# A change to a kernel

A Trainium2 kernel in Tile. Each change is traced through the code before it is run; then its result is given, and at the end why.

## The inputs

From the reference program:

~~~python
D_MODEL = 1024
BATCH = 1
SEQ = 1024
DEPTH = 1
MEM_LEN = 256
CHUNK = 128
SG_GROUPS = 8
SG_GROUP_DIM = 64
SG_WIDTH = SG_GROUPS * SG_GROUP_DIM
MLA_HEADS = 8
MLA_NOPE = 64
MLA_ROPE = 32
MLA_V = 64
MLA_QK = MLA_NOPE + MLA_ROPE
MLA_Q_RANK = 384
MLA_KV_RANK = 256
MLA_WIDTH = MLA_HEADS * MLA_V
MEM_HEADS = 4
MEM_HEAD_DIM = 128
MEM_WIDTH = MEM_HEADS * MEM_HEAD_DIM
N_BRANCH = 3
D_FF = 2816
ROPE_BASE = 10000.0
EPS = 1e-6
Q_BLOCK = 128
NEG = -1e30
COL_U = 0
COL_V = COL_U + SG_WIDTH
COL_CQ = COL_V + SG_WIDTH
COL_CKV = COL_CQ + MLA_Q_RANK
COL_KR = COL_CKV + MLA_KV_RANK
COL_QM = COL_KR + MLA_ROPE
COL_GATE = COL_QM + MEM_WIDTH
IN_COLS = COL_GATE + N_BRANCH * D_MODEL
kernel_name = "hybrid_gated_sgu_mla_memxattn_macaron"
_drawn_inputs = setup_inputs
def setup_inputs(seed: int = 0) -> dict:
    key = jax.random.key(seed)
    ks = iter(jax.random.split(key, 40))
    def nrm(shape, scale):
        return jax.random.normal(next(ks), shape, jnp.float32) * scale
    def gain(n):
        return 1.0 + nrm((DEPTH, n), 0.05)
    L = DEPTH
    d = D_MODEL
    x = nrm((BATCH, SEQ, d), 1.0)
    mem = nrm((BATCH, MEM_LEN, d), 1.0)
    offset = jax.random.randint(next(ks), (BATCH, 1), 0, 1024, dtype=jnp.int32)
    positions = offset + jnp.arange(SEQ, dtype=jnp.int32)[None, :]
    return {
        "x": x,
        "mem": mem,
        "positions": positions,
        "ffn1_norm": gain(d),
        "ffn1_w_gu": nrm((L, d, 2 * D_FF), d ** -0.5),
        "ffn1_w_down": nrm((L, D_FF, d), D_FF ** -0.5),
        "mix_norm": gain(d),
        "w_in": nrm((L, d, IN_COLS), d ** -0.5),
        "b_gate": nrm((L, N_BRANCH * d), 0.02),
        "sg_ln_g": gain(SG_WIDTH),
        "sg_ln_b": nrm((L, SG_WIDTH), 0.02),
        "sg_w": nrm((L, SG_GROUPS, CHUNK, CHUNK), 0.5 * CHUNK ** -0.5),
        "sg_b": 1.0 + nrm((L, SG_GROUPS, CHUNK), 0.1),
        "mla_cq_norm": gain(MLA_Q_RANK),
        "mla_w_uq": nrm((L, MLA_Q_RANK, MLA_HEADS * MLA_QK), MLA_Q_RANK ** -0.5),
        "mla_ckv_norm": gain(MLA_KV_RANK),
        "mla_w_ukv": nrm((L, MLA_KV_RANK, MLA_HEADS * (MLA_NOPE + MLA_V)), MLA_KV_RANK ** -0.5),
        "mla_q_norm": gain(MLA_QK),
        "mla_k_norm": gain(MLA_QK),
        "mem_norm": gain(d),
        "mem_w_kv": nrm((L, d, 2 * MEM_WIDTH), d ** -0.5),
        "mem_q_norm": gain(MEM_HEAD_DIM),
        "mem_k_norm": gain(MEM_HEAD_DIM),
        "w_branch_a": nrm((L, SG_WIDTH, d), SG_WIDTH ** -0.5),
        "w_branch_b": nrm((L, MLA_WIDTH, d), MLA_WIDTH ** -0.5),
        "w_branch_c": nrm((L, MEM_WIDTH, d), MEM_WIDTH ** -0.5),
        "w_out": nrm((L, d, d), d ** -0.5),
        "ffn2_norm": gain(d),
        "ffn2_w_gu": nrm((L, d, 2 * D_FF), d ** -0.5),
        "ffn2_w_down": nrm((L, D_FF, d), D_FF ** -0.5),
    }
def setup_inputs(seed=0):
    import zlib
    import numpy as np
    out = dict(_drawn_inputs(seed))
    spreads = {}
    factors = {'ffn1_norm': 2.752,
     'b_gate': 8.0,
     'sg_ln_g': 53.845,
     'sg_ln_b': 200.0,
     'mla_cq_norm': 8.0,
     'mla_ckv_norm': 8.0,
     'mla_q_norm': 8.0,
     'mla_k_norm': 8.0,
     'mem_norm': 8.0,
     'mem_q_norm': 8.0,
     'mem_k_norm': 8.0,
     'ffn2_norm': 3.354,
     'sg_b': 8.0}
    for name, (base, spread) in spreads.items():
        noise = np.random.default_rng([zlib.crc32(name.encode()), seed]).standard_normal(out[name].shape)
        drawn = base * np.exp(spread * noise) if base else spread * noise
        out[name] = __import__('jax').numpy.asarray(drawn.astype(out[name].dtype))
    for name, factor in factors.items():
        out[name] = (out[name] * factor).astype(out[name].dtype)
    return out
~~~

## The kernel

This version passes the check below. Parts that the changes do not touch are left out, as marked.

~~~python
from contextlib import ExitStack, nullcontext
import concourse.bass as bass
import concourse.tile as tile
from concourse import mybir
from concourse._compat import with_exitstack
from concourse.masks import make_identity
F32 = mybir.dt.float32
F32R = mybir.dt.float32r
BF16 = mybir.dt.bfloat16
I32 = mybir.dt.int32
ACT = mybir.ActivationFunctionType
ALU = mybir.AluOpType
AXX = mybir.AxisListType.X
P = 128
D = 1024
# ... lines 16 to 35 left out
class Kernel:
# ... lines 37 to 41 left out
        self.hp = pool("hp", 16)
        self.xp = pool("xp", 10)
        self.wp = pool("wp")
# ... lines 45 to 48 left out
        return self.hp.tile([P, 2, 512], dt, name="h4", tag="h", bufs=16)
# ... lines 50 to 52 left out
    def x4(self, dt=F32):
        return self.xp.tile([P, 2, 512], dt, name="x4", tag="x", bufs=10)
    def split_pair(self, room=None):
        return tuple((room or self.x4)(F32R).rearrange("p a w -> p (a w)") for _ in range(2))
    def raw(self):
        return self.wp.tile([P, D], F32, name="raw", tag="raw", bufs=3)
    def wide(self, tag):
        return self.wp.tile([P, D], F32R, name=tag, tag=tag, bufs=5)
    def row(self):
        return self.tp.tile([P, 512], F32, name="t", tag="t", bufs=6)
    def fetch(self, src, rooms=()):
        n, width = src.shape[1:]
        per, rooms = D // width, list(rooms)
        for k0 in range(0, n, per):
            m = min(per, n - k0)
            raw = rooms.pop(0)().rearrange("p a w -> p (a w)") if rooms else self.raw()
            raw = raw[:, :m * width]
            self.nc.sync.dma_start(raw, src[:, k0:k0 + m, :].rearrange("p k w -> p (k w)"))
            yield m, width, raw
    def load(self, src, tiles=None, **kw):
        return self.convert(self.fetch(src), tiles, **kw)
    def convert(self, fetched, tiles=None, pool=()):
        out, at = [], 0
        for m, width, raw in fetched:
# ... lines 77 to 190 left out
    def rope_tables(self, rope_g, pos_i, inv):
# ... lines 192 to 208 left out
        def rnd(dst, src, unit):
            v.tensor_scalar(dst, src, MAGIC * unit, MAGIC * unit, op0=ALU.add, op1=ALU.subtract)
# ... lines 211 to 224 left out
        for key, unit in (("h", 2**22), ("m", 2**11), ("i", 1)):
            c = Fraction(unit) / (2 * pi)
# ... lines 227 to 229 left out
            pieces.append((t[key], [float(x / unit) for x in (hi, mid, c - hi - mid)]))
# ... lines 231 to 276 left out
    def norm_feed(self, acc, x, w, eng=None, late=False):
        sq = self.row()[:, :w]
        i = self.nc.scalar.activation(sq, x, ACT.Square)
        if late:
# ... lines 281 to 285 left out
    def token_sums(self, acc, late=False, bank=None):
        n = acc.shape[-1] // P
        b = (bank or self.bank)()[:, :n]
        for t in range(n):
            i = self.nc.tensor.matmul(
                b[:, t:t + 1], acc[:, t * P:(t + 1) * P], self.ones, start=True, stop=True)
            if late and t == 0:
                self.after(i, self.last)
        return b
    def norm_scale(self, r, late=False, bank=None):
        n = r.shape[-1]
        b = (bank or self.bank)()
        for t in range(n):
            i = self.nc.tensor.transpose(
                b[:, t * P:(t + 1) * P], r[:, t:t + 1].to_broadcast([P, P]), self.ident)
            if late and t == 0:
# ... lines 302 to 528 left out
    def mem_kv(self, p, filler):
# ... lines 530 to 532 left out
        with tc.tile_pool(name="memkv", bufs=1) as q:
# ... lines 534 to 539 left out
            for c in range(DT):
                acc = self.norm_feed(acc, x[:, c], ML, late=c == 0)
            next(filler)
            r = self.rms(self.token_sums(acc, late=True), ML // P, D)
            next(filler)
            scale = self.norm_scale(r, late=True)
# ... lines 546 to 566 left out
    def mem_attention(self, h, kt, vv, filler):
        nc, a, tc = self.nc, self.a, self.tc
        scale = MD ** -0.5
        with tc.tile_pool(name="mematt", bufs=1) as p:
# ... lines 571 to 605 left out
            def turn(i):
# ... lines 607 to 613 left out
            def value(i):
                pt = st.pop(i)
# ... lines 616 to 633 left out
            turn(0)
# ... lines 635 to 637 left out
            turn(1)
# ... lines 639 to 642 left out
            turn(2)
            fill(1)
            value(2)
            turn(3)
# ... lines 647 to 656 left out
    def attention(self):
# ... lines 658 to 670 left out
        with tc.tile_pool(name="att", bufs=1) as p:
# ... lines 672 to 717 left out
            def turn(h, j):
# ... lines 719 to 737 left out
            def value(h, j):
                o = self.bank()[:, :2 * P]
                pts = st.pop((h, j))
# ... lines 741 to 772 left out
            for n in range(len(steps) + 2):
# ... lines 774 to 780 left out
                if 0 <= n - 1 < len(steps):
                    turn(*steps[n - 1])
# ... lines 783 to 787 left out
        dt = lambda shape, n: self.dram.tile(shape, F32, name=n)
        self.vd = dt([P, NT, H * VD], "vd")
        self.qd = dt([H // 2, P, NT, 2 * QK], "qd")
        self.kd = dt([H // 2, P, NT, 2 * QK], "kd")
        md, mc = dt([DT, 2, P, 512], "md"), dt([DT, 2, P, 512], "mc")
        pairs = lambda n: [tuple(x[:, i] for x in norm.op[n][p]) for p in range(2) for i in range(2)]
        h = [pairs("b12") + pairs("b22"), pairs("b11") + pairs("b21")]
        with tc.tile_pool(name="lt", bufs=1) as self.lp:
            self.latent_gains(self.lp)
            self.qkv(*self.latent(h))
        ya = self.sgu(h)
        def sink_a(d, f, sig, ps):
            nc.vector.tensor_tensor(sig, sig, ps, op=ALU.mult)
            nc.sync.dma_start(md[d, f], sig)
        def sink_c(d, f, sig, ps):
            m = self.row()
            nc.sync.dma_start(m, md[d, f])
            nc.vector.tensor_tensor(sig, sig, ps, op=ALU.mult)
            nc.gpsimd.tensor_tensor(sig, sig, m, op=ALU.add)
            nc.sync.dma_start(mc[d, f], sig)
        branch_a = self.branches(0, ya, sink_a)
        with tc.tile_pool(name="mem", bufs=1) as p:
            kv = self.mem_kv(p, branch_a)
            yc = self.mem_attention(h, *kv, branch_a)
        for _ in self.branches(2, yc, sink_c):
            pass
        yb = self.attention()
        merged = [self.hrows() for _ in range(2)]
        for d in range(DT):
            wb = self.load(a["w_branch"][1, d])
            for f in range(2):
                sig, m = self.row(), self.row()
                nc.sync.dma_start(sig, self.sig[DT + d][:, f])
                nc.sync.dma_start(m, mc[d, f])
                b = self.bank()
                self.branch(b, wb, yb, f)
                nc.vector.tensor_tensor(sig, sig, b, op=ALU.mult)
                nc.gpsimd.tensor_tensor(sig, sig, m, op=ALU.add)
                self.split(*merged[f][d], sig)
        return merged
    def project(self, merged, norm, sink):
        nc, a = self.nc, self.a
        tasks = []
        for half in range(2):
            for c in range(DT):
                w = self.load(a["w_out"][c])
                b = self.bank()
                for k in range(DT):
                    self.mm3(b, w[k], merged[half][k], k == 0, k == DT - 1)
                x = norm.x(half, c)
                nc.vector.tensor_tensor(x, x, b, op=ALU.add)
                norm.feed(half, c)
                sink(half, c)
                if tasks:
                    tasks.pop(0)()
            tasks = norm.first() if half == 0 else tasks
        for t in tasks:
            t()
    def store(self, rows, half, c):
        cols = slice(half * 512, half * 512 + 512)
        n = 1 if half == 1 and c >= DT - 2 else 2
        if n == 1 or c % 2:
            self.nc.sync.dma_start(
                self.out[c - n + 1:c + 1, :, cols].rearrange("c p t -> p c t"),
                rows.t[half, c // 2][:, c % 2 - n + 1:c % 2 + 1])
    def run(self):
        nc, tc, a = self.nc, self.tc, self.a
        x1d, x2d = (self.dram.tile([2, DT // 2, P, 2, 512], F32, name=n) for n in ("x1d", "x2d"))
        def from_input(rows, half, p):
            cols = slice(half * 512, half * 512 + 512)
            nc.sync.dma_start(
                rows.take(half, p), a["x"][2 * p:2 * p + 2, :, cols].rearrange("c p t -> p c t"))
        def keep(dst, rows, half, c):
            if c % 2:
                nc.sync.dma_start(dst[half, c // 2], rows.t[half, c // 2])
        with tc.tile_pool(name="f1", bufs=1) as fp, self.banks("f1ps") as self.pm:
            self.constants()
            g_ffn1 = self.const.tile([P, DT], F32, name="g_ffn1")
            norm = OpNorm(self, Rows(self), lambda: g_ffn1, True)
            ffn = SwiGLU(self, a["ffn1_w_gu"], a["ffn1_w_down"], fp, norm, 1)
# ... lines 868 to 874 stand in the diff
            norm = OpNorm(self, rows, lambda: self.g_mix)
            gates = Gates(self, a["w_gate"], fp, norm)
            r0 = self.const.tile([P, 4], F32, name="r0")
            first = norm.first()
            first[1] = lambda: (nc.vector.tensor_copy(r0, norm.r[0]), norm.turn(0))
            def sink(half, c):
                norm.feed(half, c)
                keep(x1d, rows, half, c)
            ffn.down(
                rows, lambda half, p: from_input(rows, half, p), sink,
                gates.schedule(first), late)
            gates.run(x1d, r0)
            self.sig = gates.z
        with self.banks("mixps") as self.pm:
            merged = self.mixer(norm)
        with tc.tile_pool(name="f2", bufs=1) as fp, self.banks("f2ps") as self.pm:
            rows = Rows(self)
            for half in range(2):
                for p in range(DT // 2):
                    nc.sync.dma_start(rows.take(half, p), x1d[half, p])
            norm = OpNorm(self, rows, lambda: self.g_ffn2)
            ffn = SwiGLU(self, a["ffn2_w_gu"], a["ffn2_w_down"], fp, norm, 2)
            for f in range(2):
                ffn.fetch(f, [ffn.w4] * 4)
            ffn.fetch(2, [ffn.w4, self.x4] * 2)
            self.project(merged, norm, lambda half, c: keep(x2d, norm.t, half, c))
            E = mybir.EngineType
            with tc.manual_schedule(engines={E.PE, E.DVE, E.Activation}):
                t1 = [ffn.w4] * 3 + [self.x4]
                ffn.units(
                    (0, 1), extra=2, kinds=(self.single, self.single, self.bank, self.bank, self.bank),
                    late=1, turn=2, rooms=lambda dt: t1.pop(0)(dt))
            ffn.spill(0, self.x4)
            ffn.up(3)
            rows = Rows(self)
            ffn.down(
                rows, lambda half, p: nc.sync.dma_start(rows.take(half, p), x2d[half, p]),
                lambda half, c: self.store(rows, half, c))
class Rows:
    def __init__(self, k):
        self.k, self.t = k, {}
    def take(self, half, p):
        self.t[half, p] = t = self.k.x4()
        return t
    def __call__(self, half, c):
        return self.t[half, c // 2][:, c % 2]
class OpNorm:
    def __init__(self, k, rows, gain, scaled=False):
        self.k, self.x, self.t, self.gain, self.scaled = k, rows, rows, gain, scaled
        self.acc, self.r, self.s, self.op = {}, {}, {}, {}
    def feed(self, half, c):
        self.acc[half] = self.k.norm_feed(self.acc.get(half), self.x(half, c), 512)
    def sums(self, half):
        k = self.k
        self.r[half] = k.rms(k.token_sums(self.acc.pop(half), late=k.last is not None), 4, D)
    def turn(self, half):
        k = self.k
        self.s[half] = k.norm_scale(self.r[half], late=k.last is not None)
    def norm(self, half, p):
        t, s, v = self.t.t[half, p], self.s[half], self.k.nc.vector
        if self.scaled:
            v.tensor_tensor(t, t, s.unsqueeze(1).to_broadcast([P, 2, 512]), op=ALU.mult)
            return t
        for k in range(2):
            c = 2 * p + k
            v.scalar_tensor_tensor(
                t[:, k], in0=t[:, k], scalar=self.gain()[:, c:c + 1], in1=s, op0=ALU.mult, op1=ALU.mult)
        return t
    def put(self, name, p, src, room=None):
        k = self.k
        hi, lo = ((room or k.h4)(F32R) for _ in range(2))
        k.split(hi, lo, src)
        self.op.setdefault(name, {})[p] = (hi, lo)
    def first(self):
        return [lambda: self.sums(0), lambda: self.turn(0), lambda: self.part(0), lambda: self.part(1)]
    def part(self, p):
        for piece in self.pieces(p):
            piece()
    def pieces(self, p):
        t, v = self.t.t, self.k.nc.vector
# ... lines 955 to 965 left out
    def t1(self, p):
# ... lines 967 to 971 left out
        self.k.nc.vector.tensor_tensor(t, t, self.t.t[1, p], op=ALU.subtract)
        return t
class Seven:
    def __init__(self, k, w, pool, norm):
        self.k, self.nc, self.norm, self.w, self.pool = k, k.nc, norm, w, pool
        self.quad, self.mark, self.summed = {}, None, set()
    def w4(self, dt=F32):
        return self.pool.tile([P, 2, 512], dt, name="w4", tag="w4", bufs=11)
    def raw(self):
        return self.k.raw().rearrange("p (a w) -> p a w", a=2)
    def fetch(self, f, rooms=None):
        t = [room() for room in rooms or [self.k.x4] * 4]
        for p in range(2):
            self.nc.sync.dma_start(t[p], self.w[f][:, 2 * p:2 * p + 2])
        self.quad[f] = t
    def sums(self, f):
        (a1, a2, sa, sb), v = self.quad[f], self.nc.vector
        a11, a12, a22, a21 = a1[:, 0], a1[:, 1], a2[:, 0], a2[:, 1]
        s2, s1, s3, s4 = sa[:, 0], sa[:, 1], sb[:, 0], sb[:, 1]
        if f in self.summed:
            return
        self.summed.add(f)
        i = v.tensor_tensor(s3, a11, a21, op=ALU.subtract)
        if self.mark is not None:
            self.k.after(i, self.mark)
        v.tensor_tensor(s2, a22, s3, op=ALU.subtract)
        v.tensor_tensor(s4, a12, s2, op=ALU.subtract)
        v.tensor_tensor(s1, a21, a22, op=ALU.add)
    def weights(self, f, part):
        k = self.k
        a1, a2, sa, sb = self.quad[f]
        src, names = {
            "a": (a1, ("a11", "a12")), "s": (sa, ("s2", "s1")), "t": (sb, ("s3", "s4")),
            "l": (a2[:, :1], ("a22",))}[part]
        n = len(names)
        hi, lo = (k.wide(x).rearrange("p (a w) -> p a w", a=2)[:, :n] for x in ("whi", "wlo"))
        k.split(hi, lo, src)
        return {x: (hi[:, i], lo[:, i]) for i, x in enumerate(names)}
    def product(self, out, w, name, op, first=True):
        for j in range(4):
            m = tuple(x[:, j % 2] for x in self.norm.op[op][j // 2])
            s = tuple(x[:, j * P:(j + 1) * P] for x in w[name])
            self.k.mm3(out, s, m, first and j == 0, j == 3, skip_group_check=True)
    def add(self, out, x, y):
        return self.nc.vector.tensor_tensor(out, x, y, op=ALU.add)
    def emit(self, *args):
        self.begin(*args)()
    def unit(self, f, after=False, begun=None):
        k, nc = self.k, self.nc
        if begun is None:
            self.sums(f)
            w = {}
            for p in "astl":
                w |= self.weights(f, p)
            del self.quad[f]
            a, x, y = (k.single(), k.single(), k.bank()) if after else (k.bank(), k.single(), k.single())
        else:
            x0, y, w, kind = begun
            a, x = kind(), kind()
            w |= self.weights(f, "l")
            del self.quad[f]
        self.product(a, w, "a11", "b11")
        p1 = k.row()
        nc.scalar.copy(p1, a)
        self.product(x, w, "s2", "t2")
        v1 = k.row()
        self.mark = self.add(v1, p1, x)
        self.product(a, w, "a12", "b21", False)
        self.emit(f, 0, 1, None, a)
        self.product(x, w, "s1", "t1", False)
        v2 = k.row()
        self.add(v2, p1, x)
        if begun is None:
            self.product(y, w, "s3", "t3")
            self.emit(f, 1, 0, v2, y)
            self.product(x, w, "s4", "b22", False)
            self.emit(f, 0, 0, p1, x)
            self.product(y, w, "a22", "t4", False)
        else:
            self.emit(f, 1, 0, v2, y)
# ... lines 1052 to 1060 stand in the diff
        f, g = fs
        us = (*fs, extra) if extra is not None else fs
        for u in us:
            if u not in w:
                self.sums(u)
                w[u] = self.weights(u, "t")
        def weigh(u, part):
            w[u] |= self.weights(u, part)
        n = 0
        for u in us:
            x[u], y[u] = (kinds[u]() for _ in range(2))
            for out, s, t in ((y[u], "s3", "t3"), (x[u], "s4", "b22")):
                self.product(out, w[u], s, t)
                if n == late and 1 not in norm.r:
                    norm.sums(1)
                    weigh(f, "a")
                    weigh(g, "a")
# ... lines 1078 to 1090 stand in the diff
            weigh(f, "a")
        norm.put("b11", 1, b11[1])
        if "a11" not in w[g]:
            weigh(g, "a")
        b21 = [norm.norm(1, 2 + p) for p in range(2)]
        put("b21", b21)
        for u in fs:
            a[u] = ka()
            self.product(a[u], w[u], "a11", "b11")
        def keep(u):
            p1[u] = k.row()
            nc.scalar.copy(p1[u], a[u])
        t2 = [norm.t2(p) for p in range(2)]
        keep(f)
        norm.put("t2", 0, t2[0], self.w4)
        keep(g)
        t1 = [norm.t1(0)]
# ... lines 1108 to 1114 stand in the diff
        weigh(g, "s")
        norm.put("t1", 0, t1[0], rooms or self.w4)
        self.emit(g, 0, 1, None, a[g])
        norm.put("t1", 1, t1[1], rooms or self.w4)
        for u in fs:
            z[u] = kz()
            self.product(z[u], w[u], "s2", "t2")
        t4 = []
        for p, u in enumerate(fs):
            v1[u] = k.row()
            self.add(v1[u], p1[u], z[u])
            self.product(z[u], w[u], "s1", "t1", False)
            t4.append(norm.t4(p))
            weigh(u, "l")
        norm.put("t4", 0, t4[0], k.x4)
        ends = []
        for p, u in enumerate(fs):
            v2 = p1[u]
            self.mark = self.add(v2, p1[u], z[u])
            ends.append(self.begin(u, 1, 0, v2, y[u]))
            if u == f:
                norm.put("t4", 1, t4[1], k.x4)
            self.product(y[u], w[u], "a22", "t4", False)
        if extra is not None:
            weigh(extra, "a")
        ends[0]()
        for u in fs:
            ends.append(self.begin(u, 0, 0, p1[u], x[u], p1[u]))
        if extra is not None:
            weigh(extra, "s")
        for end in ends[1:]:
            end()
        for u in fs:
            self.emit(u, 1, 1, v1[u], y[u])
            del self.quad[u]
        if extra is not None:
            self.unit(extra, begun=(x[extra], y[extra], w[extra], kz))
class Gates(Seven):
    def __init__(self, k, w, pool, norm):
        super().__init__(k, w, pool, norm)
        self.z = [k.dram.tile([P, 2, 512], F32, name=f"gate{i}") for i in range(3 * DT)]
        self.o = {}
    def schedule(self, first):
        x4, h4, raw = self.k.x4, self.k.h4, self.raw
        sums, turn = first[:2]
        r, b, t = zip(*(self.norm.pieces(p) for p in range(2)))
        return {
            (4, 0): [lambda: self.fetch(0, [h4, x4, raw, h4]), lambda: self.fetch(1, [h4, x4, raw, h4])],
            (4, 2): [lambda: self.sums(0)], (4, 3): [lambda: self.sums(1)],
            (5, 1): [sums], (5, 2): [turn], (5, 3): [r[0]], (5, 4): [b[0]],
            (6, 0): [lambda: self.fetch(2, [self.w4] * 4), t[0]], (6, 1): [r[1]], (6, 2): [lambda: self.sums(2)], (6, 3): [b[1]], (6, 4): [t[1]]}
    def begin(self, f, i, half, row, ps, into=None):
        k, n = self.k, 2 * f + i
        if n not in self.o:
            self.o[n] = [(self.raw if n != 3 else self.k.x4)(), 0]
        o = self.o[n]
        d = o[0][:, half]
        if row is not None:
            self.add(d, row, ps)
            ps = d
        def end():
            self.nc.scalar.activation(d, ps, ACT.Sigmoid, bias=k.b_gate[:, n:n + 1])
            o[1] += 1
            if o[1] == 2:
                self.nc.sync.dma_start(self.z[n], self.o.pop(n)[0])
        return end
    def run(self, x1d, r0):
        k, norm, x4, w4 = self.k, self.norm, self.k.x4, self.w4
        last = 3 * DT // 2 - 1
        E = mybir.EngineType
        with k.tc.manual_schedule(engines={E.PE, E.DVE, E.Activation}):
            self.units((0, 1), extra=2, kinds=(k.bank, k.single, k.single, k.bank, k.bank), late=1, turn=2)
        with k.tc.manual_schedule(engines={E.PE}):
            for f in range(3, last + 1):
                self.fetch(f, [x4] * 4 if f % 2 else [x4, w4, x4, w4])
                if f == last:
                    k.w_cq = list(k.fetch(k.a["w_cq"], [x4, x4]))
                    for p in range(2):
                        norm.t.t[0, p] = w4()
                        self.nc.sync.dma_start(norm.t.t[0, p], x1d[0, p])
# ... lines 1195 to 1197 left out
                self.unit(f)
            for p in range(2):
                norm.put("b12", p, norm.t.t[0, p])
class SwiGLU(Seven):
    KT = FT // 2
    def __init__(self, k, w_gu, w_down, pool, norm, n):
        super().__init__(k, w_gu, pool, norm)
        self.w_down, self.hid, self.sg = w_down, {}, {}
        self.td = {
            i: k.dram.tile([P, self.KT, 512], F32, name=f"td{i}_{n}")
            for i in ("b11", "b21", "b22", "t1", "t2", "t3", "t4")}
    def hidden(self, f):
        if f not in self.hid:
            self.hid[f] = self.raw()
        return self.hid[f]
    def gate(self, f, col, sg):
        h = self.hid[f][:, col]
        self.nc.vector.tensor_tensor(h, h, sg, op=ALU.mult)
    def begin(self, f, i, half, row, ps, into=None):
# ... lines 1217 to 1227 left out
        else:
            self.add(self.hidden(f)[:, 1 - half], row, ps)
            if half == 1:
                return lambda: self.gate(f, 0, self.sg.pop(f))
        return lambda: None
    def start(self, load_x, load_g):
        k, nc, norm, E = self.k, self.nc, self.norm, mybir.EngineType
        v = nc.vector
        bank = {0: [k.bank() for _ in range(2)], 1: [k.single() for _ in range(2)]}
        scale = {}
        def feed(half, c):
            norm.feed(half, c)
            x, g = norm.x(half, c), norm.gain()[:, c:c + 1]
            if half == 0:
                v.tensor_scalar(x, x, g, None, op0=ALU.mult)
            else:
                nc.scalar.activation(x, x, ACT.Copy, scale=g)
        def rows(half, cs):
            a1, a2 = self.quad[0]
            for c in cs:
                for b, t in zip(bank[half], ((a1, c // 4), (a2, 1 - c // 4))):
                    w = t[0][:, t[1], c % 4 * P:c % 4 * P + P]
                    k.last = nc.tensor.matmul(b, w, norm.x(half, c), start=c == 0, stop=c == DT - 1)
        def keep(half):
            if not half:
                scale[2] = self.w4()
            scale[half] = scale[2][:, half]
            nc.scalar.copy(scale[half], norm.s[half])
        def leave(half):
            if 0 not in self.hid:
                self.hidden(0)
            if not half:
                gate[2] = self.w4()
            gate[half] = gate[2][:, half]
            for d, x in zip((gate[half], self.hid[0][:, 1 - half]), bank[half]):
                nc.scalar.copy(d, x)
        def finish():
            for half in range(2):
                v.tensor_tensor(gate[half], gate[half], scale[half], op=ALU.mult)
                nc.scalar.activation(gate[half], gate[half], ACT.Silu)
            for half in range(2):
                h = self.hid[0][:, 1 - half]
                v.tensor_tensor(h, h, scale[half], op=ALU.mult)
            for half in range(2):
                self.gate(0, 1 - half, gate[half])
        gate, d = {}, []
        t = norm.t.t
        with k.tc.manual_schedule(engines={E.PE, E.DVE, E.Activation, E.SP}):
            load_x(0, 0)
            load_g()
            self.fetch(0, [self.w4] * 2)
            for p in range(1, 4):
                load_x(0, p)
            self.fetch(1, [self.w4] * 4)
            for p in range(4):
                load_x(1, p)
            self.fetch(2, [self.w4] * 4)
            for c in range(4):
                feed(0, c)
            rows(0, range(4))
            for c in range(4, DT):
                feed(0, c)
                if c % 2:
                    p = c // 2 - 2
                    d.append(k.x4())
                    v.tensor_tensor(d[p], t[0, 2 + p], t[0, p], op=ALU.subtract)
            norm.sums(0)
            self.sums(1)
            rows(0, (4, 5))
            norm.turn(0)
            rows(0, (6, 7))
            t[0, 0], t[0, 1] = d
            w = {}
            for c in range(4):
                feed(1, c)
            t3, b22 = norm.norm(0, 0), norm.norm(0, 2)
            rows(1, range(4))
            w[1] = self.weights(1, "t")
            for c in (4, 5):
                feed(1, c)
            norm.put("t3", 0, t3)
            norm.put("b22", 0, b22)
            t3, b22 = norm.norm(0, 1), norm.norm(0, 3)
            for c in (6, 7):
                feed(1, c)
            rows(1, (4, 5))
            norm.sums(1)
            norm.put("t3", 1, t3)
# ... lines 1316 to 1331 stand in the diff
        ta, tb = (room or self.raw)(), self.w4()
        b11, b12, b21, b22 = h1[:, 1], h1[:, 0], h2[:, 1], h2[:, 0]
        sub = lambda d, x, y: nc.gpsimd.tensor_tensor(d, x, y, op=ALU.subtract)
        t1, t2, t3, t4 = ta[:, 0], ta[:, 1], tb[:, 0], tb[:, 1]
        sub(t1, b12, b11)
        sub(t2, b22, t1)
        sub(t3, b22, b12)
        sub(t4, b21, t2)
        for n, t in (("b11", b11), ("b21", b21), ("b22", b22), ("t3", t3), ("t1", t1), ("t2", t2), ("t4", t4)):
            nc.sync.dma_start(self.td[n][:, j], t)
    def up(self, first):
        with self.k.tc.manual_schedule(engines={mybir.EngineType.PE}):
            for f in range(first, FT):
                if f not in self.quad:
                    self.fetch(f)
                self.unit(f, f == first)
                if f % 2 and f < FT - 1:
                    self.spill(f // 2)
    def down(self, rows, load, sink, tasks=(), aside=iter(()), ahead=3):
        k, nc, KT, x = self.k, self.nc, self.KT, rows
        E = mybir.EngineType
        v = nc.vector
        steps = [range(j, min(j + 2, KT)) for j in range(0, KT, 2)]
        last = len(steps) - 1
        loops = [("a11", "b11"), ("a12", "b21"), ("s2", "t2"), ("s3", "t3"), ("a22", "t4"), ("s1", "t1"), ("s4", "b22")]
        order = [(n, s) for n in range(len(loops)) for s in range(len(steps))]
        quad = [{} for _ in steps]
        ready, split = {}, {}
        def weight(s, name):
            js = steps[s]
            t = (self.w4 if name == "a12" or name == "a21" and s > 3 else k.h4)()[:, :len(js)]
            half, cols = (int(name[2]) - 1), slice(512 * (int(name[1]) - 1), 512 * int(name[1]))
            src = self.w_down[2 * js[0] + half:2 * js[-1] + half + 1:2, :, cols]
            nc.sync.dma_start(t, src.rearrange("j p w -> p j w"))
            quad[s][name] = t
        def operand(n, s):
            js = steps[s]
            t = self.w4()[:, :len(js)]
            nc.sync.dma_start(t, self.td[loops[n][1]][:, js[0]:js[-1] + 1])
            ready[n, s] = t
        parts = [(1, 2), (1, 3), (0, 2), (0, 3), (0, 0), (0, 1), (1, 0), (1, 1)]
        def fetch(n, s):
            if n == 0:
                weight(s, "a11")
            operand(n, s)
            if n == 1:
                weight(s, "a12")
            if n == 0 and s:
                weight(s - 1, "a21")
            if n == 1 and s == 0:
                weight(last, "a21")
            if n == 2:
                weight(s, "a22")
            if parts and (n, s) >= (0, 3):
                load(*parts.pop(0))
        def sums(name, s):
            q = quad[s]
            d, a, b, op = {
                "s3": ("a11", "a11", "a21", ALU.subtract), "s2": (None, "a22", "s3", ALU.subtract),
                "s4": ("a12", "a12", "s2", ALU.subtract), "s1": ("a21", "a21", "a22", ALU.add)}[name]
            t = q[d] if d else self.raw()[:, :len(steps[s])]
            v.tensor_tensor(t, q[a], q[b], op=op)
            q[name] = t
        def prepare(n, s):
            m = len(steps[s])
            t = ready.pop((n, s))
            wh, wl = (k.wide(y).rearrange("p (a w) -> p a w", a=2) for y in ("whi", "wlo"))
            if m == 1:
                wh, th, wl, tl = wh[:, :1], wh[:, 1:], wl[:, :1], wl[:, 1:]
            else:
                th, tl = (k.wide(y).rearrange("p (a w) -> p a w", a=2) for y in ("whi", "wlo"))
            if loops[n][0] == "s2":
                sums("s2", s)
                sums("s4", s)
                quad[s]["s2"], t2 = None, quad[s]["s2"]
                k.split(wh, wl, t2)
            else:
                k.split(wh, wl, quad[s][loops[n][0]])
            k.split(th, tl, t)
            split[n, s] = wh, wl, th, tl
        def half(banks, r, c):
            v.scalar_tensor_tensor(r, in0=banks[c], scalar=0.5, in1=r, op0=ALU.mult, op1=ALU.add)
        banks, held, copies = None, [], []
        todo = list(order)
        work = {}
        def at(n, s, *fs):
            work.setdefault((n, s), []).extend(fs)
# ... lines 1419 to 1425 left out
        def run(fs):
            for f in fs:
                f()
        def keep():
            b = banks
            copies.extend(self.raw() for _ in range(2))
            for c in range(4):
                nc.scalar.activation(copies[c // 2][:, c % 2], b[c], ACT.Copy, scale=0.5)
        def more(h, p, i):
            v.tensor_tensor(x.t[h, p], x.t[h, p], copies[i], op=ALU.add)
        for s in range(last + 1):
            at(0, s, lambda s=s: s and sums("s3", s - 1))
            at(3, s, lambda s=s: sums("s1", s))
            at(1, s, lambda: next(aside, None))
            if s:
                at(4, s, lambda: next(aside, None), lambda: next(aside, None))
        at(1, 0, lambda: sums("s3", last))
        for i, (h, p, c) in enumerate([(1, 0, 0), (1, 1, 1), (1, 2, 0), (1, 3, 1), (0, 2, 0), (0, 3, 1)]):
            at(1 if i < 4 else 2, (3, 4, 5, 5, 0, 1)[i], lambda h=h, p=p, c=c: more(h, p, c))
        for key, fs in dict(tasks).items():
            at(*key, *fs)
        with k.tc.manual_schedule(engines={E.PE, E.SP, E.DVE, E.Activation}):
            for _ in range(ahead):
                fetch(*todo.pop(0))
            prepare(0, 0)
            for i, (n, s) in enumerate(order):
                js = steps[s]
                if (n, s) == (0, 2):
                    self.spill(KT - 1)
                if todo:
                    fetch(*todo.pop(0))
                if s == 0:
                    if n == 1:
                        keep()
# ... lines 1460 to 1474 left out
                held.append((js, split.pop((n, s))))
# ... lines 1476 to 1484 left out
                for f in work.pop((n, s), ()):
# ... lines 1486 to 1509 left out
    at = 0
# ... lines 1511 to 1550 left out
~~~

## The check

Each version is built for the chip and then run in the instruction-level simulator with its race detector on. The run must end, and the outputs must be finite and agree with the reference within bounds. A version can fail by a data race, a semaphore race, a deadlock, NaN or inf, wrong values, a read of memory that it has not written, or a refusal by the build. The simulator fills memory that was never written with NaN and refuses most reads of bytes that still belong to an earlier tile. Tile gives a tile its slot at its first write; tiles of one tag take their slots in the order in which the code first writes them, while other ready work may be reordered; a deadlock over slots is found when the kernel is built. The race detector takes semaphore waits and drains, with what follows from them, as order. Queue order serves between TensorE's matmuls and transposes, except in the row-tile case below; on another engine it does not order a compute instruction's write after an earlier compute instruction's read, whatever the distance. It also counts as data races, when nothing orders them, two engines on one PSUM bank and 32-partition quadrant, reads included; two matmuls from different row tiles of one tiling mode into one bank and quadrant; and two Pool instructions in which different Q7 cores both read or both write the same 16 partitions, the cores being counted from each operand's start partition. A wait on an engine's compute instruction covers its earlier compute instructions. Most reads of SBUF or PSUM bytes last written under another tensor's name are refused, padding included.

## Change 1, to the kernel above

~~~diff
--- before.py
+++ after.py
@@ -868,7 +868,7 @@
             ffn.start(
                 lambda half, p: from_input(norm.t, half, p),
                 lambda: nc.sync.dma_start(g_ffn1, a["ffn1_norm"]))
-            ffn.up(3)
+            ffn.up(4)
             late = self.late_constants()
             next(late)
             rows = Rows(self)
@@ -1052,9 +1052,9 @@
             self.product(y, w, "a22", "t4", False)
             self.emit(f, 0, 0, v2, x0)
         self.emit(f, 1, 1, v1, y)
-    def units(self, fs, w=(), extra=None, kinds=None, late=0, turn=1, asides=(), rooms=None):
+    def units(self, fs, w=(), extra=None, kinds=None, late=0, turn=1, rooms=None):
         k, nc, norm = self.k, self.nc, self.norm
-        w, asides = dict(w), list(asides)
+        w = dict(w)
         kf, kg, kh, ka, kz = kinds or (k.single, k.bank, None, k.single, k.bank)
         kinds = dict(zip((*fs, extra), (kf, kg, kh)))
         x, y, a, z, p1, v1 = ({} for _ in range(6))
@@ -1078,13 +1078,9 @@
                 if n == turn:
                     norm.turn(1)
                 n += 1
-        def aside():
-            if asides:
-                asides.pop(0)()
         def put(name, src, rooms=None):
             for p in range(2):
                 norm.put(name, p, src[p], rooms)
-        aside()
         b11 = [norm.norm(1, p) for p in range(2)]
         norm.put("b11", 0, b11[0])
         if "a11" not in w[f]:
@@ -1108,7 +1104,6 @@
         norm.put("t2", 1, t2[1], self.w4)
         weigh(f, "s")
         t1.append(norm.t1(1))
-        aside()
         for u in fs:
             self.product(a[u], w[u], "a12", "b21", False)
         self.emit(f, 0, 1, None, a[f])
@@ -1316,16 +1311,20 @@
             norm.put("b22", 1, b22)
             rows(1, (6, 7))
             norm.turn(1)
+            keep(0)
+            keep(1)
+            leave(0)
+            leave(1)
             self.sums(2)
             w[2] = self.weights(2, "t")
-            keep(0)
-            leave(0)
-            leave(1)
+            self.fetch(3)
             t1 = [self.w4] * 3 + [k.x4]
-            self.units((1, 2), w, turn=None, asides=[lambda: keep(1)], rooms=lambda dt: t1.pop(0)(dt))
+            self.units((1, 2), w, turn=None, rooms=lambda dt: t1.pop(0)(dt))
+            self.sums(3)
+            self.unit(3)
             finish()
-            self.fetch(3)
             self.spill(0, k.x4)
+            self.spill(1)
     def spill(self, j, room=None):
         nc = self.nc
         h1, h2 = self.hid.pop(2 * j), self.hid.pop(2 * j + 1)
~~~

### Trace

**Step 1. The diff, in order.**
- `run`: `ffn.up(3)` becomes `ffn.up(4)`. The unit loop starts one later.
- `units` signature and body: `asides` goes, with the helper `aside()` and its two call points.
- `start`: `keep(0)`, `keep(1)`, `leave(0)`, `leave(1)` now stand right after `norm.turn(1)`, before `self.sums(2)`. They touch the PSUM tiles of `norm.s` and `bank`, tag `w4` (bufs 11), and tag `raw` (bufs 3) through `hidden(0)`.
- `start`: `self.fetch(3)` moves before `units` (tag `x`, bufs 10). `self.sums(3)` and `self.unit(3)` are placed before `finish()`. `self.spill(1)` is added after `self.spill(0, k.x4)`.

**Step 2. Does the loop in `up` still cover each unit and spill once?** The old loop began with f = 3: `unit(3, True)`, then `spill(1)`, since 3 is odd and below FT - 1. The new one begins with f = 4: `fetch(4)`, `unit(4, True)`, no spill because 4 is even; then f = 5 gives `spill(2)`. `start` now does unit 3 and `spill(1)`. The last trips are unchanged, and `spill(KT - 1)` stays in `down`. The second FFN in `run` calls `ffn.up(3)` by itself and does not use `start`. No unit or spill is lost or doubled.

**Step 3. Is anything dropped with `asides`?** The old list held one entry, `keep(1)`, run at the first `aside()`. The second call found the list empty. `keep(1)` now runs earlier by name. Its source `norm.s[1]` is written by `norm.turn(1)`, which precedes it. `scale[2]` is made by `keep(0)`, one line earlier, so `scale[1] = scale[2][:, 1]` exists. The calls of `units` in `Gates.run` and `run` pass no `asides`. This part is sound.

**Step 4. Do the earlier `keep`/`leave` read finished PSUM?** `leave(0)` and `leave(1)` copy `bank[half]` by `nc.scalar.copy`. The last matmuls there are `rows(0, (6, 7))` and `rows(1, (6, 7))`, both earlier in the code. The operands are PSUM reads and SBUF writes on ScalarE, which are legal. Tile adds the waits. The four bank tiles are given back sooner than before, which loosens PSUM pressure. `norm.s[1]` is still read by DVE in `norm.norm(1, p)` inside `units`; two engines reading one bank could collide, but Tile serialises accesses of two engines to one bank within a tensor.

**Step 5. Does `fetch(3)` find `x` slots before `units`?** `load_x` takes 8 tiles, and `d` takes 2: ten in all. `t[0, 0], t[0, 1] = d` drops two originals, whose last reads are `rows(0, range(4))` and the subtractions, all earlier. `fetch(3)` names four tiles, but only `t[0]` and `t[1]` are written by its DMAs, and two slots are free for them. `sa` and `sb` are first written in `self.sums(3)`, after `units`. Inside `units` one `x4` for `t1` and four for `t4` follow as the row tiles retire. The bodies of `t2` and part of `t1` are left out, so the exact retirement there cannot be counted. No failure is shown here.

**Step 6. `w4`.** `scale[2]` and `gate[2]` take 2, units 1 and 2 hold 8 quadrant tiles, and the two of unit 0 retire after `rows(1, (6, 7))`. That makes 10 of 11, the same as before, since `keep(0)` and `leave` already stood before `units`. After `units` the eight quadrant tiles are gone by `del self.quad[u]`. `unit(3)` takes its quadrants from `x4`, not `w4`. Nothing new blocks here.

**Step 7. How many `raw` tiles are alive at `unit(3)`?** `hidden(f)` does `self.hid[f] = self.raw()`. `Seven.raw` returns `self.k.raw()`, which is `self.wp.tile([P, D], F32, name="raw", tag="raw", bufs=3)`. By the new order:
- `hid[0]`: first written in `leave(0)`, slot 1. Its last uses are the `h` multiply and `self.gate(0, 1 - half, ...)` in `finish()`, then `spill(0)`.
- `hid[1]`: first written in `units` at `self.begin(u, 1, 0, v2, y[u])`, slot 2. Read by `spill(0)`.
- `hid[2]`: the same in `units`, slot 3. Read by `spill(1)`.
- `hid[3]`: first written in `unit(3)` by `self.emit(f, 1, 0, v2, y)`, whose `else` branch does `self.add(self.hidden(f)[:, 1 - half], row, ps)`. That is a fourth tile on three slots.

In the old order `finish()` and `spill(0, k.x4)` came before unit 3. Slots 1 and 2 were then free, `hid[3]` took one, and `spill(1)` took the other for `ta`: hid 2, hid 3, ta = 3.

**Step 8. Can a slot open for `hid[3]` by reordering?** The oldest holder is `hid[0]`. Its release depends on all its accessors, among them `v.tensor_tensor(h, h, scale[half], op=ALU.mult)` in `finish()`, on DVE. The writer of `hid[3]` is `self.add`, also `nc.vector.tensor_tensor`. Both lie in `start`'s block `k.tc.manual_schedule(engines={E.PE, E.DVE, E.Activation, E.SP})`, if the printed indentation is read as it stands, so DVE keeps code order. The add for `hid[3]` stands ahead of `finish()`. It waits for the slot of `hid[0]`; that slot waits for DVE instructions behind the add. The cycle is closed.

Could `hid[1]` or `hid[2]` free a slot instead? `hid[1]` is read only for spilling in `spill(0)`, on GpSimd and by SP DMAs. GpSimd is not held to code order, but `spill(0)` pops `hid[0]` too and its `t1 = b12 - b11` reads `h1 = hid[0]` after `finish()` has scaled it. Its `sub(t3, b22, b12)` also needs `hid[0]`, and its only subtraction with an input from `hid[1]` and none from `hid[0]` needs `t1` or `t2`. So `hid[1]` is not released before `finish()` either. `hid[2]` is released by `spill(1)`, which reads `h2 = hid[3]` in the same subtractions, so it waits for `hid[3]` itself. All three slots are shut.

**Step 9. Do the left-out lines 1217 to 1227 matter?** They hold the i = 0 side of `begin`. The i = 1 side with the `hidden(f)` write is printed, and unit 3 must take it. The left-out lines could add users of the tile, not remove one.

**Step 10. `spill(1)` after that.** It would need a further `raw` for `ta` while hid 2 and hid 3 live: 3 of 3 once `hid[0]` and `hid[1]` have gone. It is fine on its own, but it is never reached.

**Step 11. Forecast.** The index changes, the dropped helper, the moved copies and the early fetch hold. The `raw` tag has three slots and four simultaneous hidden tiles, with the fourth's first write ahead, on the ordered DVE queue, of the work that frees the first. This holds on every schedule and is met while slots are assigned at the build. A deadlock over slots is expected.

Verdict before the run: it deadlocks (chance of passing: 3 in 100).

### Result

The version deadlocked.

~~~text
DeadlockException: Deadlock detected!
Tile h4_3269 (needed by I-3270, InstDMACopy from kernel.py::1364) is waiting for a slot of tag 'h' of pool 'hp' (bufs=16); all of that tag's slots are held by h4_262, h4_263, h4_266, h4_267, h4_307, h4_308, h4_311, h4_312, h4_401, h4_402, h4_409, h4_410, h4_419, h4_420, h4_423, h4_424.
Tile raw_716 (needed by I-717, InstTensorTensor from kernel.py::1016) is waiting for a slot of tag 'raw' (without tag= or offset=, a tile's tag is its name) of pool 'wp' (bufs=3); all of that tag's slots are held by raw_327, raw_582, raw_601.
If the tiles on a line above must be live at the same time, raise bufs= for their tag or give some of them another tag.
  line 1546, in kernel: with _tile.TileContext(nc, schedule_with_timeline_sim=True) as tc:
~~~

## Trying a fix

Steps 7 and 8 found this: raw_716, needed at line 1016, is `hid[3]`; raw_327, raw_582 and raw_601 are `hid[0]` to `hid[2]`, and bufs=3. `self.unit(3)` must follow `finish()` and `spill(0)`. The h4_3269 line is a later down-weight load behind the stalled units.

~~~diff
--- before.py
+++ after.py
@@ -1322,7 +1322,7 @@
             self.units((1, 2), w, turn=None, rooms=lambda dt: t1.pop(0)(dt))
             self.sums(3)
-            self.unit(3)
             finish()
             self.spill(0, k.x4)
+            self.unit(3)
             self.spill(1)
     def spill(self, j, room=None):
~~~

`finish()` and `spill(0, k.x4)` need nothing of unit 3, so `hid[0]` and `hid[1]` give up their slots before `hid[3]`. Then `hid[2]`, `hid[3]` and the `ta` of `spill(1)` make 3 of 3. The `ta` of `spill(0)` now takes an `x` slot beside the four tiles of `fetch(3)`; the five `x4` operands of `units` make it 10 of 10, and they are retiring. Left-out PSUM helpers leave some risk. Chance of passing: 87 in 100.

The patched version passed the check.

The pass confirms the slot cycle over `raw` and that the `h` wait goes with it; the patched version was not run on a chip. The patch cures the fault for the check. It gives up unit 3 ahead of `finish()`; the early copies, `fetch(3)` and `sums(3)` stay. "`self.unit(3)` must follow" is too strong: another tag for `hid[3]` would also open the cycle. If "they are retiring" is meant of the five `x4` operands, it is false: the `t1` and `t4` operands are read again by `self.product` in unit 3 and in the units of `up`. The slots that come free for the next fetch are those of the `ta` of `spill(0)` and of unit 3's own tiles.

## Why change 1 failed

A slot passes on only after every accessor of its tile, and a write that waits for a slot holds back all that follows it on an engine kept in code order. This is Tile's slot allocation, seen in the code and the message. Before the change `finish()` and `spill(0, k.x4)` stood ahead of unit 3, so the first two hidden tiles could retire in time.

On a chip. The build stops while the instructions are being ordered, so no program exists and nothing reaches a chip.

The trace in hindsight. Steps 7 and 8 decided it, and the message and the pass of the patched version agree with them.

Step 6, "10 of 11", is short: inside `units` the `t2` operands take four more `w4` tiles and `t1` three, so slots must turn over there. The message names no `w4` wait.

Step 8, "its only subtraction with an input from `hid[1]` and none from `hid[0]`": there are two, `sub(t2, b22, t1)` and `sub(t4, b21, t2)`; both still depend on `t1`, so the conclusion holds. The same step says that `hid[1]` "is read only for spilling in `spill(0)`". That is false: `begin` with i = 1 and half = 1 returns `self.gate(f, 0, self.sg.pop(f))`, a DVE multiply that reads and writes `hid[1]` in `units`. It stands before unit 3, so the conclusion is unchanged.

The trace did not name the `h` wait. Step 5 left the `x` count open on left-out lines; the patched version, which keeps the early `fetch(3)`, shows that the tag suffices. Step 9 rested on left-out lines, and nothing in the runs contradicts it.

To carry over. When a unit of work is moved ahead of the code that finishes and spills earlier results, count the live tiles of each tag at its first write, and check whether the releasing instructions stand behind that write on an engine kept in code order, or wait for the write itself or for work behind it.
